# A change to a kernel

A Trainium2 kernel in raw Bass. Each change is traced through the code before it is run; then its result is given, and at the end why.

## The inputs

From the reference program:

~~~python
D_MODEL = 1024
BATCH = 1
SEQ = 512
DEPTH = 2
N_MIXERS = 2
N_SSD_LAYERS = (DEPTH + 1) // 2
N_ATTN_LAYERS = DEPTH // 2
SSD_EXPAND = 2
SSD_D_INNER = SSD_EXPAND * D_MODEL
SSD_HEADDIM = 64
SSD_HEADS = SSD_D_INNER // SSD_HEADDIM
SSD_D_STATE = 128
SSD_GROUPS = 8
SSD_HPG = SSD_HEADS // SSD_GROUPS
SSD_CONV = 5
SSD_CHUNK = 128
SSD_GN = SSD_GROUPS * SSD_D_STATE
SSD_CONV_DIM = SSD_D_INNER + 2 * SSD_GN
SSD_IN_DIM = SSD_D_INNER + SSD_CONV_DIM + 2 * SSD_HEADS
ATTN_HEADS = 8
ATTN_HEAD_DIM = 64
ATTN_V_HEAD = 2 * ATTN_HEAD_DIM
ATTN_QK_DIM = ATTN_HEADS * 2 * ATTN_HEAD_DIM
ATTN_V_DIM = ATTN_HEADS * ATTN_V_HEAD
ATTN_IN_DIM = 2 * ATTN_QK_DIM + 2 * ATTN_V_DIM
Q_BLOCK = 128
REL_BUCKETS = 32
REL_MAX_DIST = 128
RMS_EPS = 1e-6
kernel_name = "bidir_hybrid_ssd_diffattn_trunk"
_drawn_inputs = setup_inputs
def setup_inputs(seed: int = 0) -> dict:
    key = jax.random.key(seed)
    ks = jax.random.split(key, 20)
    f32 = jnp.float32
    nrm = lambda k, shape, scale: jax.random.normal(k, shape, f32) * scale
    NS, NA = N_SSD_LAYERS, N_ATTN_LAYERS
    x = jax.random.normal(ks[0], (BATCH, SEQ, D_MODEL), f32)
    norm_w = 1.0 + nrm(ks[1], (DEPTH, D_MODEL), 0.1)
    ssd_w_in = nrm(ks[2], (NS, D_MODEL, SSD_IN_DIM), D_MODEL ** -0.5)
    ssd_conv_w = nrm(ks[3], (NS, SSD_CONV, SSD_CONV_DIM), SSD_CONV ** -0.5)
    ssd_conv_b = nrm(ks[4], (NS, SSD_CONV_DIM), 0.02)
    dt0 = jnp.exp(jax.random.uniform(ks[5], (NS, 2, SSD_HEADS), f32)
                  * (math.log(0.1) - math.log(0.001)) + math.log(0.001))
    ssd_dt_bias = dt0 + jnp.log(-jnp.expm1(-dt0))
    ssd_a_log = jnp.log(jax.random.uniform(ks[6], (NS, 2, SSD_HEADS), f32, 1.0, 16.0))
    ssd_d = 1.0 + nrm(ks[7], (NS, SSD_HEADS), 0.1)
    ssd_norm_w = 1.0 + nrm(ks[8], (NS, SSD_D_INNER), 0.1)
    ssd_w_out = nrm(ks[9], (NS, SSD_D_INNER, D_MODEL), SSD_D_INNER ** -0.5)
    attn_w_in = nrm(ks[10], (NA, D_MODEL, ATTN_IN_DIM), D_MODEL ** -0.5)
    attn_q_norm = 1.0 + nrm(ks[11], (NA, ATTN_HEAD_DIM), 0.1)
    attn_k_norm = 1.0 + nrm(ks[12], (NA, ATTN_HEAD_DIM), 0.1)
    attn_lambda = nrm(ks[13], (NA, 4, ATTN_HEAD_DIM), 0.1)
    attn_subln = 1.0 + nrm(ks[14], (NA, ATTN_V_HEAD), 0.1)
    attn_w_out = nrm(ks[15], (NA, ATTN_V_DIM, D_MODEL), ATTN_V_DIM ** -0.5)
    rel_bias = nrm(ks[16], (REL_BUCKETS, ATTN_HEADS), 0.5)
    return {"x": x, "norm_w": norm_w,
            "ssd_w_in": ssd_w_in, "ssd_conv_w": ssd_conv_w, "ssd_conv_b": ssd_conv_b,
            "ssd_dt_bias": ssd_dt_bias, "ssd_a_log": ssd_a_log, "ssd_d": ssd_d,
            "ssd_norm_w": ssd_norm_w, "ssd_w_out": ssd_w_out,
            "attn_w_in": attn_w_in, "attn_q_norm": attn_q_norm, "attn_k_norm": attn_k_norm,
            "attn_lambda": attn_lambda, "attn_subln": attn_subln, "attn_w_out": attn_w_out,
            "rel_bias": rel_bias}
def setup_inputs(seed=0):
    import zlib
    import numpy as np
    out = dict(_drawn_inputs(seed))
    spreads = {}
    factors = {'attn_q_norm': 3.129, 'attn_k_norm': 3.475, 'attn_lambda': 8.0}
    for name, (base, spread) in spreads.items():
        noise = np.random.default_rng([zlib.crc32(name.encode()), seed]).standard_normal(out[name].shape)
        drawn = base * np.exp(spread * noise) if base else spread * noise
        out[name] = __import__('jax').numpy.asarray(drawn.astype(out[name].dtype))
    for name, factor in factors.items():
        out[name] = (out[name] * factor).astype(out[name].dtype)
    return out
~~~

## The kernel

This version passes the check below. Parts that the changes do not touch are left out, as marked.

~~~python
import math
from contextlib import ExitStack
from typing import NamedTuple
import numpy as np
import concourse.bass as bass
from concourse import mybir
F32 = mybir.dt.float32
F32R = mybir.dt.float32r
ALU = mybir.AluOpType
ACT = mybir.ActivationFunctionType
AXX = mybir.AxisListType.X
ds = bass.ds
P = 128
L = 512
NC = L // P
D = 1024
KT = D // P
# ... lines 18 to 32 left out
AH = 8
SEG = 128
UPH = KT // 2
U_O1 = UNITS_SSD
U_AT = U_O1 + UNITS_O1
U_O2 = U_AT + AH * UPH
U_END = U_O2 + 2 * (AH // 2)
# ... lines 40 to 44 left out
PC_W, PC_B, PC_NS, PC_N0, PC_N1, PC_D = 0, TAPS * CT, TAPS * CT + CT, TAPS * CT + CT + GT, \
    TAPS * CT + CT + GT + KT, TAPS * CT + CT + GT + 2 * KT
# ... lines 47 to 67 left out
def fixed(u):
    return Unit(0, RING, u)
# ... lines 70 to 78 left out
def build(nc, x, norm_w, ssd_w_in, ssd_conv_w, ssd_conv_b, ssd_dt_bias, ssd_a_log, ssd_d,
# ... lines 80 to 82 left out
    with stack:
# ... lines 84 to 90 left out
        hn_hi = sb("hn_hi", [P, KT, L], F32R)
        hn_lo = sb("hn_lo", [P, KT, L], F32R)
        par = sb("par", [P, PC_END])
        ident = sb("ident", [P, P])
# ... lines 95 to 153 left out
        bank = [stack.enter_context(nc.psum_tensor(f"bank{i}", [P, L], F32)) for i in range(8)]
# ... lines 155 to 158 left out
        par_in, par_in_p, bc_in, dtw_in, rel_in = sem("par_in"), sem("par_in_p"), sem("bc_in"), sem("dtw_in"), sem("rel_in")
        consts, par_fix, par_t, par_done = sem("consts"), sem("par_fix"), sem("par_t"), sem("par_done")
        ss_done, ms_done, rstd_done, hn_nat, hn_half = (
            sem("ss_done"), sem("ms_done"), sem("rstd_done"), sem("hn_nat"), sem("hn_half"))
        hn_t, hn_hi_done, hn_done = sem("hn_t"), sem("hn_hi_done"), sem("hn_done")
# ... lines 164 to 171 left out
        hi_done, lo_done, unit_done = sem("hi_done"), sem("lo_done"), sem("unit_done")
# ... lines 173 to 181 left out
        gs_hi, gs_done, ssq_mm, ssq_sb, rstdy, xres_in, h_half = (
            sem("gs_hi"), sem("gs_done"), sem("ssq_mm"), sem("ssq_sb"), sem("rstdy"), sem("xres_in"), sem("h_half"))
# ... lines 184 to 187 left out
        qkvz_in, qk_sqd, qk_ms, qk_rs, qk_ready, tqk_done, qk_hi, qk_lo = (
            sem("qkvz_in"), sem("qk_sqd"), sem("qk_ms"), sem("qk_rs"), sem("qk_ready"), sem("tqk_done"),
# ... lines 190 to 219 left out
        w_raw_k = [w_raw[:, s, :].rearrange("p (k n) -> p k n", k=KT) for s in range(RING)]
# ... lines 221 to 227 left out
        stage = x_nat[:, :, :].rearrange("p c w -> p (c w)")
# ... lines 229 to 232 left out
        par_rows = ((stage[:, 0:P], cw[0:P, :]),
                    (stage[0:32, P:2 * P], cw[P:P + 32, :]),
                    (stage[32:64, P:2 * P], ssd_conv_b.rearrange("a (t c) -> (a t) c", c=P)),
                    (stage[64:80, P:2 * P], ssd_norm_w.rearrange("a (t c) -> (a t) c", c=P)),
                    (stage[80:96, P:2 * P], norm_w.rearrange("a (t c) -> (a t) c", c=P)),
                    (stage[96:112, 2 * P:2 * P + 2], ssd_d.rearrange("a (t c) -> (a t) c", c=2)))
# ... lines 239 to 241 left out
        dtw_two = w_hi[:, 3, :].rearrange("p (k t n) -> p k t n", k=KT, t=2)
        dtw_raw = w_raw[:, 3, 0:KT * 2 * HEADS].rearrange("p (k n) -> p k n", k=KT)
# ... lines 244 to 292 left out
        def _(sp):
# ... lines 294 to 306 left out
            sp.dma_start(w_raw[:, 3, 0:KT * 2 * HEADS].rearrange("p (k n) -> p k n", k=KT),
# ... lines 308 to 332 left out
            for n in range(UNITS_O1):
# ... lines 334 to 337 left out
                out_load(fixed(U_O1 + n), wout, *divmod(n, UNITS_O1 // 2))
# ... lines 339 to 367 left out
            for n in range(UPH * 2):
                if n % UPH == 0:
                    load_bias(3, n // UPH)
                out_load(fixed(U_O2 + n), awout, *O2_UNITS[n])
# ... lines 372 to 378 left out
        def _(pool):
            own = Own(pool, own_p)
            for dst, src in par_rows[3:]:
                pool.dma_start(dst, src).then_inc(par_in_p, 16)
# ... lines 383 to 386 left out
            own(nc.gpsimd.memset(ident[:, :], 0.0))
            nc.gpsimd.affine_select(out=ident[:, :], in_=ident[:, :], compare_op=ALU.not_equal, fill=1.0,
# ... lines 389 to 394 left out
            nc.gpsimd.tensor_tensor(fold[:, :], ident[:, 0:2 * HEADS], ident[:, 2 * HEADS:P], ALU.add)
# ... lines 396 to 406 left out
            def split_lo(u):
                s = u.slot
                pool.wait_ge(hi_done, u.u + 1)
                nc.gpsimd.tensor_tensor(w_lo[:, s, :], w_raw[:, s, :], f32(w_hi[:, s, :]), ALU.subtract)\
                    .then_inc(lo_done, 1)
# ... lines 412 to 417 left out
            for n in range(AHEAD):
                split_lo(fixed(n))
# ... lines 420 to 445 left out
                    pool.wait_ge(sq_in, g * 2 + j + 1)
                    nc.gpsimd.tensor_tensor(sq_acc[:, :], sq_acc[:, :], sq[:, j, :], ALU.add).then_inc(sq_done, 1)
                    pool.wait_ge(sq_done, g * 2 + j + 1)
            def ssd_iteration(m, half, slots=range(SLOTS), scan=True):
                last_g = isinstance(m, int) and m * 2 + half == GROUPS - 1
                for slot in range(SLOTS):
                    if slot == 0 and last_g:
                        scale_x_dec(GROUPS - 1)
                    if slot in slots:
                        if slot == 0 and last_g:
                            pool.wait_ge(gs_done, 4)
                        split_lo(ssd_unit(m, half, slot).plus(AHEAD))
                    if scan and slot == 0 and not last_g:
                        scale_x_dec(m * 2 + half)
                    if scan and slot > 3 and slot in slots:
                        mask_rows(m * 2 + 1 + half, range(2 * slot - 8, 2 * slot - 6))
                    if scan and slot == 2 and not (isinstance(m, int) and m * 2 + half == 0):
                        squares(m * 2 + half - 1)
            ssd_iteration(-1, 1, range(2, 5), scan=False)
            pool.wait_ge(rows_in, 32)
            for r in range(2):
                pair_ = rows[:, r::HPG, :].rearrange("p d (c n) -> p d c n", c=NC)
                nc.gpsimd.tensor_tensor(pair_, pair_, below[:, :, :].unsqueeze(2).to_broadcast([P, 2, NC, P]),
                                        ALU.add).then_inc(mask_first, 1)
            ssd_iteration(-1, 1, range(5, 6), scan=False)
            ssd_iteration(0, 0)
            ssd_iteration(0, 1)
            with pool.Fori(1, 3) as m:
                ssd_iteration(m, 0)
                ssd_iteration(m, 1)
            ssd_iteration(3, 0)
            ssd_iteration(3, 1, range(2))
            for n in range(UNITS_O1):
                if n == 6:
                    squares(GROUPS - 1)
                split_lo(fixed(U_O1 + n + AHEAD))
                if n == 1:
                    bias_table()
                if n == 6:
                    pool.wait_ge(ssq_sb, 1)
                    power(small[:, 16:20], small[:, 12:16], NC).then_inc(rstdy, 1)
            pool.wait_ge(h_ms, 1)
            power(small[:, 36:40], small[:, 32:36], NC).then_inc(h_rstd, 1)
            def head_norm_squares(a):
                pool.wait_ge(qkvz_in, a * NC + NC)
                nc.gpsimd.tensor_tensor(qk_sq[:, :, :], qkvz[:, :, 0:2 * SEG], qkvz[:, :, 0:2 * SEG],
                                        ALU.mult).then_inc(qk_sqd, 1)
            def stage_ops(m, half, s, has):
                it = m * 2 + 2 + half
                if s == 1:
                    if has(1):
                        pool.wait_ge(qk_ms, it)
                        power(stat[:, 16:32], stat[:, 0:16], 4 * NC).then_inc(qk_rs, 1)
                par_ = (half + 1) % 2
                if s == 3:
                    if has(3):
                        pool.wait_ge(o_ms, it - 2)
                        power(stat[:, 52:56], stat[:, 48:52], NC).then_inc(o_rs, 1)
                    if has(1):
                        pool.wait_ge(v_hi_done, it)
                        nc.gpsimd.tensor_tensor(v_lo[:, par_, :, :], qkvz[:, :, 2 * SEG:3 * SEG],
                                                f32(v_hi[:, par_, :, :]), ALU.subtract).then_inc(v_lo_done, 1)
            def head_iteration(m, half, it=None):
                def has(back):
                    return it is None or 0 <= it - back < AH
                for s in range(8):
                    if s == 0 and has(1):
                        head_norm_squares(m * 2 + 1 + half)
                    if s % 2 == 0:
                        split_lo(head_unit(m, half, s // 2).plus(AHEAD))
                    stage_ops(m, half, s, has)
            for it in range(4):
                head_iteration(it // 2 - 1, it % 2, it)
            with pool.Fori(1, 3) as m:
                head_iteration(m, 0)
                head_iteration(m, 1)
            head_norm_squares(AH - 1)
            pool.wait_ge(qk_ms, AH)
            power(stat[:, 16:32], stat[:, 0:16], 4 * NC).then_inc(qk_rs, 1)
            pool.wait_ge(qk_ready, AH)
            split_lo(fixed(U_O2 + 3))
            def o_power(hd):
                pool.wait_ge(o_ms, hd + 1)
                power(stat[:, 52:56], stat[:, 48:52], NC).then_inc(o_rs, 1)
            def add_partial(n, c):
                pool.wait_ge(part_in, n + 1)
                part = out_sb[:, c, 0:512]
                nc.gpsimd.tensor_tensor(part, part, partial[c], ALU.add).then_inc(part_done, 1)
            o_power(AH - 3)
            pool.wait_ge(v_hi_done, AH)
            nc.gpsimd.tensor_tensor(v_lo[:, 1, :, :], qkvz[:, :, 2 * SEG:3 * SEG], f32(v_hi[:, 1, :, :]),
                                    ALU.subtract).then_inc(v_lo_done, 1)
            split_lo(fixed(U_O2 + 4))
            for c in range(NC):
                add_partial(c, c)
            split_lo(fixed(U_O2 + 5))
            o_power(AH - 2)
            split_lo(fixed(U_O2 + 6))
            split_lo(fixed(U_O2 + 7))
            o_power(AH - 1)
            pool.wait_ge(part_done, NC)
            add_partial(NC, NC - 1)
        @block.scalar
        def _(act):
            own = Own(act, own_a)
            def split_hi(u):
                s = u.slot
                act.wait_ge(raw_in[s], u.loaded)
                after(act, unit_done, u.plus(1 - RING).u)
                if isinstance(u.m, int) and u.u == 3:
                    act.wait_ge(dt_mm, 1)
                nc.scalar.copy(w_hi[:, s, :], w_raw[:, s, :]).then_inc(hi_done, 1)
            for dst, src in par_rows[:3]:
                act.dma_start(dst, src).then_inc(par_in, 16)
            for c in range(NC):
                act.wait_ge(x_in[c], 16)
                nc.scalar.activation(junk[c], xs[:, c, :], ACT.Square, accum_out=small[:, c:c + 1])\
                    .then_inc(ss_done, 1)
            act.wait_ge(rstd_done, 3)
            nc.scalar.mul(xs[:, 2, 0:512], xs[:, 2, 0:512], small[:, 10:11]).then_inc(hn_half, 1)
            split_hi(fixed(0))
            act.wait_ge(par_done, 1)
            for k in range(KT):
                act.wait_ge(hn_t, k + 1)
                nc.scalar.activation(hn_hi[:, k, :], bank[k][:, :], ACT.Copy,
                                     scale=par[:, PC_N0 + k:PC_N0 + k + 1]).then_inc(hn_hi_done, 1)
                if k == 1:
                    act.dma_start(bias64[:, 0, :],
# ... lines 574 to 582 left out
            for n in range(1, AHEAD):
                split_hi(fixed(n))
            act.wait_ge(bc_in, 32)
            act.wait_ge(hn_done, KT)
            nc.scalar.activation(a_part, bias64[:, 1, :], ACT.Exp).then_inc(sp_a, 1)
            split_hi(fixed(AHEAD))
# ... lines 589 to 593 left out
            def evacuate(m, half, slot):
# ... lines 595 to 597 left out
                act.wait_ge(unit_done, u.u + 1)
# ... lines 599 to 671 left out
            def gated_hi(t):
                if t == 0:
                    act.wait_ge(unit_done, UNITS_SSD)
                act.wait_ge(g_done, t + 1)
                after(act, gs_done, t - KT + 1)
                dst = hn_hi[:, t, :] if t < KT else oT_hi[:, t - KT, :]
                nc.scalar.activation(dst, gT[:, t, :], ACT.Copy,
                                     scale=par[:, PC_NS + t:PC_NS + t + 1]).then_inc(gs_hi, 1)
            def ssd_iteration(m, half, slots=range(SLOTS), scan=True):
                last_g = isinstance(m, int) and m * 2 + half == GROUPS - 1
                for slot in range(SLOTS):
# ... lines 683 to 689 left out
                    elif slot in slots:
                        split_hi(ssd_unit(m, half, slot).plus(AHEAD))
# ... lines 692 to 696 left out
                    if slot == 1 and last_g:
                        split_hi(ssd_unit(m, half, slot).plus(AHEAD))
# ... lines 699 to 712 left out
            split_hi(ssd_unit(-1, 1, 3).plus(AHEAD))
# ... lines 714 to 726 left out
            split_hi(ssd_unit(-1, 1, 4).plus(AHEAD))
# ... lines 728 to 737 left out
            for n in range(UNITS_O1):
# ... lines 739 to 742 left out
                split_hi(fixed(U_O1 + n + AHEAD))
                if n == 0:
                    copy_state(GROUPS - 1)
                if n == 12:
                    act.wait_ge(unit_done, U_O1 + 12)
# ... lines 748 to 756 left out
            for k in range(NC, KT):
# ... lines 758 to 773 left out
            def stage_ops(m, half, s, has):
# ... lines 775 to 817 left out
                if s == 7:
                    if has(0):
                        if not (isinstance(it, int) and it == 0):
                            act.wait_ge(unit_done, it * UPH + (U_AT + UPH))
# ... lines 822 to 824 left out
                        for c in range(NC):
                            if isinstance(it, int) and it == 0 and c < NC - 1:
                                act.wait_ge(row_mm, c + 1)
                            elif isinstance(it, int) and it == 0:
                                act.wait_ge(unit_done, U_AT + UPH)
# ... lines 830 to 834 left out
            def head_iteration(m, half, it=None):
                def has(back):
                    return it is None or 0 <= it - back < AH
                for s in range(8):
                    if s % 2 == 0:
                        split_hi(head_unit(m, half, s // 2).plus(AHEAD))
# ... lines 841 to 856 left out
            def partial_sum(c):
                if c < NC - 1:
                    act.wait_ge(part_mm, c + 1)
                else:
                    act.wait_ge(unit_done, U_O2 + 3)
                nc.scalar.copy(partial[c], bank[c][:, :]).then_inc(part_in, 1)
            split_hi(fixed(U_O2 + 3))
            o_copy(AH - 3)
            act.wait_ge(qkvz_in, AH * NC)
            nc.scalar.copy(v_hi[:, 1, :, :], qkvz[:, :, 2 * SEG:3 * SEG]).then_inc(v_hi_done, 1)
            act.wait_ge(gate_done, AH - 1)
            nc.scalar.activation(ztan[:, :, :], qkvz[:, :, 3 * SEG:4 * SEG], ACT.Tanh, scale=0.5).then_inc(ztan_done, 1)
            o_square(AH - 3)
            probs_hi(AH - 2, 1)
            exps(AH - 2, 2, 0)
            probs_hi(AH - 2, 2)
            exps(AH - 2, 3, 0)
            act.wait_ge(s_done, (AH - 1) * 2 * NC)
            act.wait_ge(tqk_done, AH * 2 - 1)
            nc.scalar.activation(qT_hi[:, 0, :], bank[4][:, :], ACT.Copy, scale=chan[:, 3:4]).then_inc(qk_hi, 1)
            act.wait_ge(tqk_done, AH * 2)
            nc.scalar.copy(qT_hi[:, 1, :], bank[5][:, :]).then_inc(qk_hi, 1)
            o_hi(AH - 3)
            probs_hi(AH - 2, 3)
            partial_sum(0)
            partial_sum(1)
            exps(AH - 1, 0, 1)
            act.wait_ge(gate_t, 1)
            nc.scalar.activation(gate_ch, bank[7][:, :], ACT.Copy, scale=chan[:, 2:3]).then_inc(gate_in, 1)
            partial_sum(2)
            partial_sum(3)
            split_hi(fixed(U_O2 + 4))
            exps(AH - 1, 1, 1)
            o_copy(AH - 2)
            probs_hi(AH - 1, 0)
            split_hi(fixed(U_O2 + 5))
            o_square(AH - 2)
            probs_hi(AH - 1, 1)
            exps(AH - 1, 2, 1)
            split_hi(fixed(U_O2 + 6))
            o_hi(AH - 2)
            probs_hi(AH - 1, 2)
            exps(AH - 1, 3, 1)
            split_hi(fixed(U_O2 + 7))
            probs_hi(AH - 1, 3)
            act.wait_ge(u_done, 1)
            nc.scalar.copy(oT_hi[:, AH - 1, :], u_last).then_inc(ot_hi, 1)
            nc.scalar.activation(o_chan[:, :], bank[7][:, :], ACT.Square).then_inc(o_sqd, 1)
            act.wait_ge(k6_mm, NC)
            act.wait_ge(part_done, NC)
            nc.scalar.copy(partial[NC - 1], bank[4 + NC - 1][:, :]).then_inc(part_in, 1)
        @block.vector
        def _(dve):
            own = Own(dve, own_v)
            V = nc.vector
            def mean_square(c):
                dve.wait_ge(ss_done, c + 1)
                V.tensor_scalar(small[:, 4 + c:5 + c], small[:, c:c + 1], 1.0 / D, EPS, ALU.mult, ALU.add)\
                    .then_inc(ms_done, 1)
            def normalise(c, a=0, b=D):
                dve.wait_ge(rstd_done, c + 1)
                V.tensor_scalar(xs[:, c, a:b], xs[:, c, a:b], small[:, 8 + c:9 + c], None, ALU.mult)\
                    .then_inc(hn_nat, 1)
            mean_square(0)
            mean_square(1)
            normalise(0)
            dve.wait_ge(par_in_p, 48)
            V.tensor_copy(stage[96:112, P:2 * P].rearrange("p (a b) -> p a b", a=2),
                          stage[96:112, 2 * P:2 * P + 2].unsqueeze(2).to_broadcast([16, 2, HD]))\
                .then_inc(par_fix, 1)
            mean_square(2)
            normalise(1)
            dve.wait_ge(par_t, 1)
            V.tensor_scalar(par[:, 0:PC_N0], bank[7][:, 0:PC_N0], 0.5, None, ALU.mult)
            V.tensor_copy(par[:, PC_N0:PC_END], bank[7][:, PC_N0:PC_END]).then_inc(par_done, 1)
            mean_square(3)
            normalise(3, 0, 512)
            normalise(2, 512)
            normalise(3, 512)
            dve.wait_ge(par_done, 1)
            for k in range(KT):
                dve.wait_ge(hn_hi_done, k + 1)
                V.scalar_tensor_tensor(hn_lo[:, k, :], bank[k][:, :], par[:, PC_N0 + k:PC_N0 + k + 1],
                                       f32(hn_hi[:, k, :]), ALU.mult, ALU.subtract).then_inc(hn_done, 1)
# ... lines 941 to 1060 left out
            def gated_lo(t):
                dve.wait_ge(gs_hi, t + 1)
                hi, lo = (hn_hi[:, t, :], hn_lo[:, t, :]) if t < KT else (oT_hi[:, t - KT, :], oT_lo[:, t - KT, :])
                V.scalar_tensor_tensor(lo, gT[:, t, :], par[:, PC_NS + t:PC_NS + t + 1], f32(hi),
                                       ALU.mult, ALU.subtract).then_inc(gs_done, 1)
# ... lines 1066 to 1136 left out
            for hf in range(2):
                dve.wait_ge(unit_done, U_O1 + (hf + 1) * UNITS_O1 // 2)
# ... lines 1139 to 1148 left out
            for k in range(NC, KT):
# ... lines 1150 to 1173 left out
            def combine(hd, q, par_):
                dve.wait_ge(e_done, (hd * NC + q) * 2 + 2)
                after(dve, t_done, hd * NC + q - 1)
                total = stat[:, SUM0 + par_ * NC + q:SUM0 + par_ * NC + q + 1]
                own(V.reciprocal(stat[:, 45:46], stat[:, 41:42]))
                own(V.tensor_scalar(stat[:, 46:47], stat[:, 45:46], total, neg_lam, ALU.mult, ALU.mult))
                V.scalar_tensor_tensor(am[:, q % 2, :], ex[:, 1, :], stat[:, 46:47], ex[:, 0, :],
                                       ALU.mult, ALU.add).then_inc(a_done, 1)
# ... lines 1182 to 1185 left out
            def stage_ops(m, half, s, has):
# ... lines 1187 to 1196 left out
                if s == 2:
                    if has(2):
                        combine(it - 2, 2, two)
                        probs_lo(it - 2, 1)
                        biased(it - 2, 3, two)
                    if has(1):
# ... lines 1203 to 1205 left out
                        V.tensor_tensor(qk, qk, stat[:, 16:32].rearrange("p (c s) -> p c s", c=NC)
                                        .unsqueeze(3).to_broadcast([P, NC, 4, HD]), ALU.mult).then_inc(qk_ready, 1)
                if s == 3:
# ... lines 1209 to 1215 left out
                    if has(2):
                        combine(it - 2, 3, two)
# ... lines 1218 to 1241 left out
                if s == 6:
                    if has(1):
                        combine(it - 1, 0, one)
# ... lines 1245 to 1253 left out
                if s == 7 and has(1):
                    combine(it - 1, 1, one)
# ... lines 1256 to 1264 left out
                head_iteration(it // 2 - 1, it % 2, it)
            OWN_H = 2 * (4 * (1 + 2) + 2)
            with dve.Fori(1, 3) as m:
                own.enter(m - 1, OWN_H)
                head_iteration(m, 0)
                head_iteration(m, 1)
            own.leave(2)
            def o_sums(hd, par_):
                total = stat[:, SUM0 + par_ * NC:SUM0 + (par_ + 1) * NC]
                V.scalar_tensor_tensor(stat[:, 88:92], total, EPS, total, ALU.mult, ALU.mult)
                dve.wait_ge(o_sqd, hd + 1)
                own(V.reduce_sum(stat[:, 56:60], o_sq[:, :, :], axis=AXX))
                V.scalar_tensor_tensor(stat[:, 48:52], stat[:, 56:60], 1.0 / SEG, stat[:, 88:92],
                                       ALU.mult, ALU.add).then_inc(o_ms, 1)
            def o_gated(hd, par_):
                dve.wait_ge(o_rs, hd + 1)
                dve.wait_ge(ot_done, hd)
                for c in range(NC):
                    ins = V.scalar_tensor_tensor(o_nat[:, c, :], bank[7][:, c * SEG:(c + 1) * SEG],
                                                 stat[:, 52 + c:53 + c], gate[:, par_, c, :], ALU.mult, ALU.mult)
                ins.then_inc(og_done, 1)
            def o_lo(hd):
                dve.wait_ge(ot_hi, hd + 1)
                V.scalar_tensor_tensor(oT_lo[:, hd, :], bank[7][:, :], chan[:, 2:3], f32(oT_hi[:, hd, :]),
                                       ALU.mult, ALU.subtract).then_inc(ot_lo, 1)
            dve.wait_ge(qk_sqd, AH)
            own(V.reduce_sum(stat[:, 64:80], qk_sq[:, :, :].rearrange("p c (s n) -> p (c s) n", n=HD), axis=AXX))
            V.tensor_scalar(stat[:, 0:16], stat[:, 64:80], 1.0 / HD, EPS, ALU.mult, ALU.add).then_inc(qk_ms, 1)
            dve.wait_ge(ztan_done, AH)
            V.scalar_tensor_tensor(ztan[:, :, :], ztan[:, :, :], 1.0, qkvz[:, :, 3 * SEG:4 * SEG],
                                   ALU.add, ALU.mult).then_inc(gate_done, 1)
            biased(AH - 2, 2, 0)
            qk = qkvz[:, :, 0:2 * SEG].rearrange("p c (s n) -> p c s n", n=HD)
            dve.wait_ge(qk_rs, AH)
            V.tensor_tensor(qk, qk, stat[:, 16:32].rearrange("p (c s) -> p c s", c=NC)
                            .unsqueeze(3).to_broadcast([P, NC, 4, HD]), ALU.mult).then_inc(qk_ready, 1)
            probs_lo(AH - 2, 1)
            o_sums(AH - 3, 1)
            combine(AH - 2, 2, 0)
            biased(AH - 2, 3, 0)
            probs_lo(AH - 2, 2)
            o_gated(AH - 3, 1)
            combine(AH - 2, 3, 0)
            dve.wait_ge(qk_hi, AH * 2 - 1)
            V.scalar_tensor_tensor(qT_lo[:, 0, :], bank[4][:, :], chan[:, 3:4], f32(qT_hi[:, 0, :]),
                                   ALU.mult, ALU.subtract).then_inc(qk_lo, 1)
            dve.wait_ge(qk_hi, AH * 2)
            V.tensor_tensor(qT_lo[:, 1, :], bank[5][:, :], f32(qT_hi[:, 1, :]), ALU.subtract).then_inc(qk_lo, 1)
            o_lo(AH - 3)
            dve.wait_ge(bias_in[1], 16 * AH // 2)
            biased(AH - 1, 0, 1)
            probs_lo(AH - 2, 3)
            combine(AH - 1, 0, 1)
            biased(AH - 1, 1, 1)
            combine(AH - 1, 1, 1)
            probs_lo(AH - 1, 0)
            biased(AH - 1, 2, 1)
            o_sums(AH - 2, 0)
            probs_lo(AH - 1, 1)
            combine(AH - 1, 2, 1)
            o_gated(AH - 2, 0)
            biased(AH - 1, 3, 1)
            o_lo(AH - 2)
            probs_lo(AH - 1, 2)
            combine(AH - 1, 3, 1)
            probs_lo(AH - 1, 3)
            total = stat[:, SUM0 + NC:SUM0 + 2 * NC]
            V.scalar_tensor_tensor(stat[:, 88:92], total, EPS, total, ALU.mult, ALU.mult)
            for c in range(NC):
                part = out_sb[:, c, 512:1024]
                dve.wait_ge(hf1_mm, c + 1)
                V.tensor_tensor(part, bank[c][:, :], part, ALU.add).then_inc(hf1_in, 1)
            dve.wait_ge(pv_done, AH)
            dve.wait_ge(gate_in, 1)
            V.tensor_tensor(u_last, bank[7][:, :], gate_ch, ALU.mult).then_inc(u_done, 1)
# ... lines 1340 to 1345 left out
            dve.wait_ge(u_done, 1)
            dve.wait_ge(ot_hi, AH)
            V.tensor_tensor(oT_lo[:, AH - 1, :], u_last, f32(oT_hi[:, AH - 1, :]), ALU.subtract).then_inc(ot_lo, 1)
            add_k6(1)
            add_k6(2)
            dve.wait_ge(osq_mm, 1)
            V.scalar_tensor_tensor(stat[:, 48:52], bank[3][:, 0:NC], 1.0 / SEG, stat[:, 88:92],
                                   ALU.mult, ALU.add).then_inc(o_ms, 1)
            dve.wait_ge(o_rs, AH)
            for hf in (1, 0):
                for c in range(NC):
                    dve.wait_ge(out_mm, (1 - hf) * NC + c + 1)
                    if hf == 0 and c < NC - 1:
                        dve.wait_ge(k6_in, c + 1)
                    elif hf == 0:
                        dve.wait_ge(part_done, NC + 1)
                    else:
                        dve.wait_ge(hf1_in, c + 1)
                    part = out_sb[:, c, hf * 512:hf * 512 + 512]
                    V.scalar_tensor_tensor(part, bank[4 - 4 * hf + c][:, :], stat[:, 52 + c:53 + c], part,
                                           ALU.mult, ALU.add).then_inc(res_done, 1)
        @block.tensor
        def _(pe):
            T = nc.tensor
            passes = ((0, 0), (0, 1), (1, 0))
            def product(dst, a, b, first, last):
                for n, (i, j) in enumerate(passes):
                    ins = T.matmul(dst, a[i], b[j], start=first and n == 0, stop=last and n == 2)
                return ins
            def col(pair_, k, c):
                return tuple(t[:, k, c * P:(c + 1) * P] for t in pair_)
            hn = (hn_hi, hn_lo)
            pe.wait_ge(consts, 1)
            for _ in range(20):
                T.transpose(bank[6][:, 0:P], ident[:, :], ident[:, :])
            pe.wait_ge(consts, 2)
            pe.wait_ge(par_in, 48)
            pe.wait_ge(par_in_p, 48)
            pe.wait_ge(par_fix, 1)
            T.transpose(bank[7][:, 0:P], stage[:, 0:P], ident[:, :])
            T.transpose(bank[7][:, P:P + 112], stage[0:112, P:2 * P], ident[0:112, 0:112]).then_inc(par_t, 1)
            def x_columns(c, ks):
                for k in ks:
                    ins = T.transpose(bank[k][:, c * P:(c + 1) * P], xs[:, c, k * P:(k + 1) * P], ident[:, :])
                    if c == NC - 1:
                        ins.then_inc(hn_t, 1)
            pe.wait_ge(hn_nat, 1)
            x_columns(0, range(KT - 1))
            pe.wait_ge(hn_nat, 2)
            x_columns(1, range(KT - 1))
            pe.wait_ge(par_done, 1)
            x_columns(0, (KT - 1,))
            x_columns(1, (KT - 1,))
            pe.wait_ge(hn_half, 1)
            x_columns(2, range(KT // 2))
            pe.wait_ge(hn_nat, 3)
            x_columns(3, range(KT // 2))
            pe.wait_ge(hn_nat, 4)
            x_columns(2, range(KT // 2, KT))
            pe.wait_ge(hn_nat, 5)
            x_columns(3, range(KT // 2, KT))
            pe.wait_ge(hi_done, 1)
            def x0_high(k):
                pe.wait_ge(hn_hi_done, k + 1)
                T.matmul(bank[0][:, :], w_hi[:, 0, k * P:(k + 1) * P], hn_hi[:, k, :], start=k == 0, stop=False)
            def x0_low(k):
                pe.wait_ge(hn_done, k + 1)
                T.matmul(bank[0][:, :], w_hi[:, 0, k * P:(k + 1) * P], hn_lo[:, k, :], start=False, stop=False)
            pe.wait_ge(hn_done, 1)
            x0_high(0)
            x0_low(0)
            x0_high(1)
            x0_high(2)
            x0_low(1)
            pe.wait_ge(dtw_lo, 1)
            for k in range(KT):
                T.matmul(bank[1][:, :], w_hi[:, 3, k * P:(k + 1) * P], hn_hi[:, k, :], start=k == 0, stop=False)
                pe.wait_ge(hn_done, k + 1)
                ins = T.matmul(bank[1][:, :], w_hi[:, 3, k * P:(k + 1) * P], hn_lo[:, k, :],
                               start=False, stop=k == KT - 1)
                if k == KT - 1:
                    ins.then_inc(dt_mm, 1)
                if k + 3 < KT:
                    x0_high(k + 3)
            def dt_columns():
                pe.wait_ge(dt_sb, 1)
                for c in range(NC):
                    ins = T.matmul(bank[3][:, c * 2 * HEADS:(c + 1) * 2 * HEADS], tmp[:, c * P:(c + 1) * P],
                                   fold[:, :], start=True, stop=True)
                ins.then_inc(dt_t, 1)
            def acs_sums():
                pe.wait_ge(sp_v, 3)
                for d, mask in enumerate((upto, from_)):
                    T.matmul(bank[6][:, d * P:(d + 1) * P], mask[:, :], da[:, :, d, :], start=True, stop=True)
                T.matmul(bank[6][:, 256:512], ones[:, :], flat(da), start=True, stop=True).then_inc(acs_mm, 1)
            def acs_columns():
                pe.wait_ge(acs_sb, 1)
                for c in range(NC):
                    ins = T.transpose(bank[5][0:2 * HEADS, c * P:(c + 1) * P],
                                      acs[:, c, :, :].rearrange("p d n -> p (d n)"), ident[:, :])
                ins.then_inc(acs_t, 1)
            def project(m, half, slot, at=None, between=None):
                u = ssd_unit(m, half, slot)
                pe.wait_ge(lo_done, u.u + 1)
                if slot == 0:
                    after(pe, off_used, (m * 2 + half) * 4)
                    if isinstance(m, int) and m == 0 and half == 0:
                        pe.wait_ge(erows_sb, 1)
# ... lines 1454 to 1457 left out
                for k in range(KT):
                    w = tuple(t[:, u.slot, k * P:(k + 1) * P] for t in (w_hi, w_lo))
                    ins = product(conv_bank(m, half, slot)[:, :], w, (hn_hi[:, k, :], hn_lo[:, k, :]), k == 0, k == KT - 1)
                    if k == at:
                        between()
                ins.then_inc(unit_done, 1)
            def scan_ops(g, slot, half):
                last_g = isinstance(g, int) and g == GROUPS - 1
                if slot == 0:
# ... lines 1467 to 1471 left out
                    for i in range(2):
                        for c in (2 * i, 2 * i + 1):
                            for j in range(2):
                                ins = T.transpose(bank[2 + i][:, (c % 2) * GW + j * P:(c % 2) * GW + (j + 1) * P],
                                                  xT[:, half, j, c * P:(c + 1) * P], ident[:, :])
                        ins.then_inc(tr_done, 1)
                if slot == 1:
# ... lines 1479 to 1482 left out
                    for c in range(NC):
                        ins = T.transpose(bt_bank(g)[:, c * P:(c + 1) * P], BT[:, c * P:(c + 1) * P], ident[:, :])
                    ins.then_inc(tr_done, 1)
                    for c in range(NC):
                        ins = T.matmul(bank[5][:, c * P:(c + 1) * P], BT[:, c * P:(c + 1) * P],
                                       CTr[:, c * P:(c + 1) * P], start=True, stop=True)
                    ins.then_inc(tr_done, 1)
                if slot == 2:
# ... lines 1491 to 1497 left out
                    for k in range(3):
                        b = bank[state_banks(g)[k]]
                        for d, (c, i) in enumerate(((k, k), (3 - k, 2 - k))):
                            ins = T.matmul(b[:, d * GW:(d + 1) * GW], B_nat[:, c, :], x_dec[:, d, i, :],
                                           start=True, stop=True)
                        ins.then_inc(st_done, 1)
                if slot == 3:
# ... lines 1505 to 1508 left out
                    for j in range(2):
                        for c in range(NC):
                            for i in range(2):
                                r = 2 * j + i
                                ins = T.matmul(bank[6 + j][i * HD:(i + 1) * HD, c * P:(c + 1) * P],
# ... lines 1514 to 1517 left out
                if slot == 3 or slot == 4 and last_g:
                    pe.wait_ge(prev_done, g + 1)
                    pe.wait_ge(prev1_in, g + 1)
                    for n in range(4) if not last_g else range(2) if slot == 3 else range(2, 4):
# ... lines 1522 to 1524 left out
                        for k in range(3):
                            c = (k + 1, 2 - k)[d]
                            ins = T.matmul(b[:, c * P:(c + 1) * P], prev[:, k, d, j * P:(j + 1) * P],
                                           CTr[:, c * P:(c + 1) * P], start=True, stop=True)
                        ins.then_inc(off_done, 1)
            def out_half(u, first_bank, kp, last, ready=None):
# ... lines 1531 to 1537 left out
                ins.then_inc(unit_done, 1)
            def out_first(u):
                w = tuple(t[:, u.slot, 0:512] for t in (w_hi, w_lo))
                pe.wait_ge(gs_hi, 1)
                for c in (0, 2, 3, 1):
                    if c == 1:
                        pe.wait_ge(silu_done, UNITS_SSD)
                    for j in range(2):
                        T.matmul(bank[c][:, :], gated(0, c)[0], w[j], start=j == 0, stop=False)
                pe.wait_ge(gs_done, 1)
                for c in range(NC):
                    T.matmul(bank[c][:, :], gated(0, c)[1], w[0], start=False, stop=False)
                pe.wait_ge(gs_done, 2)
# ... lines 1551 to 1553 left out
                ins.then_inc(unit_done, 1)
            def gated(k, c):
                return col(hn, k, c) if k < KT else col((oT_hi, oT_lo), k - KT, c)
            def out_unit(n):
                hf, kp = divmod(n, UNITS_O1 // 2)
                u = fixed(U_O1 + n)
# ... lines 1560 to 1566 left out
                else:
                    out_half(u, 4 * hf, kp, kp == UNITS_O1 // 2 - 1, ready=gs_done if hf == 0 else None)
            def next_t(k):
                for c in range(NC):
                    ins = T.transpose(bank[k][:, c * P:(c + 1) * P], h[:, c, k * P:(k + 1) * P], ident[:, :])
# ... lines 1572 to 1582 left out
            for k in (2, 3, 4, 5, 6, 7, 0, 1):
                if k > 1:
                    x0_low(k)
                ins = T.matmul(bank[0][:, :], w_lo[:, 0, k * P:(k + 1) * P], hn_hi[:, k, :],
# ... lines 1587 to 1589 left out
            ins.then_inc(unit_done, 1)
# ... lines 1591 to 1600 left out
            for n in range(SLOTS - 2, UNITS_O1):
                out_unit(n)
                if n == 6:
                    pe.wait_ge(sq_done, 2 * GROUPS)
                    for c in range(NC):
                        ins = T.matmul(bank[4][:, c:c + 1], sq_acc[:, c * P:(c + 1) * P], ones[:, 0:1],
# ... lines 1607 to 1613 left out
            def head_unit_part(u, it_free, p, kk):
# ... lines 1615 to 1618 left out
                for c in range(NC):
                    if k == 0:
                        after(pe, qkvz_in, it_free + c + 1)
                    ins = product(bank[c][:, :], col(hn, k, c), w, k == 0, k == KT - 1)
                if kk == 1:
                    ins.then_inc(unit_done, 1)
            def first_rows(u):
                pe.wait_ge(lo_done, u.u + 1)
                for c in range(NC):
                    for kk in range(2):
                        w = tuple(t[:, u.slot, kk * 512:kk * 512 + 512] for t in (w_hi, w_lo))
                        ins = product(bank[c][:, :], col(hn, KT - 2 + kk, c), w, False, kk == 1)
                    ins.then_inc(row_mm if c < NC - 1 else unit_done, 1)
# ... lines 1632 to 1655 left out
            def probs_t(hd, q):
                pe.wait_ge(a_done, hd * NC + q + 1)
                after(pe, at_lo, hd * NC + q)
                for c in range(NC):
                    ins = T.transpose(bank[6][:, c * P:(c + 1) * P], am[:, q % 2, c * P:(c + 1) * P], ident[:, :])
# ... lines 1661 to 1669 left out
            def o_natural(hd):
                pe.wait_ge(o_copied, hd + 1)
                for c in range(NC):
                    ins = T.transpose(bank[7][:, c * P:(c + 1) * P], o_chan[:, c * P:(c + 1) * P], ident[:, :])
                ins.then_inc(o_back, 1)
            def o_channels(hd):
                pe.wait_ge(og_done, hd + 1)
                for c in range(NC):
                    ins = T.transpose(bank[7][:, c * P:(c + 1) * P], o_nat[:, c, :], ident[:, :])
                ins.then_inc(ot_done, 1)
            def qk_channels(hd):
                pe.wait_ge(qk_ready, hd + 1)
                after(pe, smax, hd * NC)
                for j in range(2):
                    for c in range(NC):
                        ins = T.transpose(bank[4 + j][:, c * P:(c + 1) * P],
                                          qkvz[:, c, j * SEG:(j + 1) * SEG], ident[:, :])
# ... lines 1687 to 1713 left out
            def out2(n, kk, rows_, done=None):
                hf, kp = O2_UNITS[n]
                u = fixed(U_O2 + n)
                k = 2 * kp + kk
                pe.wait_ge(lo_done, u.u + 1)
                pe.wait_ge(ot_lo, k + 1)
                w = tuple(t[:, u.slot, kk * 512:kk * 512 + 512] for t in (w_hi, w_lo))
                if n == 0 and kk == 0:
                    pe.wait_ge(qkvz_in, AH * NC)
                for c in rows_:
                    if n == 3 and kk == 0:
                        pe.wait_ge(part_in, c + 1)
                    ins = product(bank[(4 if n == 6 else 0) + c][:, :], col((oT_hi, oT_lo), k, c), w,
                                  k in (0, AH - 1) or n == 6, k >= AH - 2 or (n == 2 and kk == 1))
                if done is not None:
                    ins.then_inc(done, 1)
            every = range(NC)
            def head_iteration(m, half, it=None):
                def has(back):
                    return it is None or 0 <= it - back < AH
                for s in range(8):
                    if it == 0 and s == 4:
                        pe.wait_ge(hT_lo, KT)
                    if it == 0 and s > 5:
                        if s == 6:
                            first_rows(head_unit(m, half, 3))
                    else:
                        head_unit_part(head_unit(m, half, s // 2), (m * 2 + 1 + half) * NC, s // 2, s % 2)
                    if it == 0 and s == 1:
                        pe.wait_ge(h_half, 2 * NC)
                        for k in range(NC, KT):
                            next_t(k)
                    stage_ops(m, half, s, has)
            for it in range(4):
                head_iteration(it // 2 - 1, it % 2, it)
            with pe.Fori(1, 3) as m:
                head_iteration(m, 0)
                head_iteration(m, 1)
            out2(0, 0, every)
            out2(0, 1, every, unit_done)
            scores(AH - 2, 2)
            o_natural(AH - 3)
            probs_t(AH - 2, 1)
            out2(1, 0, every)
            out2(1, 1, (0, 1))
            scores(AH - 2, 3)
            probs_t(AH - 2, 2)
            out2(1, 1, (2, 3), unit_done)
            qk_channels(AH - 1)
            out2(2, 0, every)
            o_channels(AH - 3)
            probs_t(AH - 2, 3)
            scores(AH - 1, 0)
            out2(2, 1, (0,), part_mm)
            out2(2, 1, (1,), part_mm)
            pe.wait_ge(gate_done, AH)
            for c in every:
                ins = T.transpose(bank[7][:, c * P:(c + 1) * P], ztan[:, c, :], ident[:, :])
            ins.then_inc(gate_t, 1)
            out2(2, 1, (2,), part_mm)
            out2(2, 1, (3,), unit_done)
            scores(AH - 1, 1)
            pe.wait_ge(gate_in, 1)
            values(AH - 2, 0)
            probs_t(AH - 1, 0)
            out2(3, 0, every)
            out2(3, 1, every, unit_done)
            scores(AH - 1, 2)
            o_natural(AH - 2)
            probs_t(AH - 1, 1)
            out2(4, 0, every)
            out2(4, 1, every, unit_done)
            scores(AH - 1, 3)
            o_channels(AH - 2)
            probs_t(AH - 1, 2)
            out2(5, 0, every)
            out2(5, 1, every)
            probs_t(AH - 1, 3)
            for c in every:
                out2(7, 0, (c,), hf1_mm)
            values(AH - 1, 1)
            pe.wait_ge(smax, AH * NC)
            out2(6, 0, (0,), k6_mm)
            out2(6, 0, (1,), k6_mm)
            out2(6, 0, (2,), k6_mm)
            pe.wait_ge(o_sqd, AH)
            out2(6, 0, (3,), k6_mm)
            pe.wait_ge(hf1_in, NC)
            for c in every:
                ins = T.matmul(bank[3][:, c:c + 1], o_chan[:, c * P:(c + 1) * P], ones[:, 0:1], start=True, stop=True)
            ins.then_inc(osq_mm, 1)
            for c in every:
                if c == NC - 1:
                    pe.wait_ge(o_ms, AH)
                out2(7, 1, (c,), out_mm)
            for c in every:
# ... lines 1810 to 1813 left out
                out2(6, 1, (c,), out_mm)
# ... lines 1815 to 1832 left out
~~~

## The check

Each version is built for the chip and then run in the instruction-level simulator with its race detector on. The run must end, and the outputs must be finite and agree with the reference within bounds. A version can fail by a data race, a semaphore race, a deadlock, NaN or inf, wrong values, a read of memory that it has not written, or a refusal by the build. The simulator fills memory that was never written with NaN and refuses most reads of bytes that still belong to an earlier tile.

## Change 1, to the kernel above

~~~diff
--- before.py
+++ after.py
@@ -1379,11 +1379,6 @@
             for _ in range(20):
                 T.transpose(bank[6][:, 0:P], ident[:, :], ident[:, :])
             pe.wait_ge(consts, 2)
-            pe.wait_ge(par_in, 48)
-            pe.wait_ge(par_in_p, 48)
-            pe.wait_ge(par_fix, 1)
-            T.transpose(bank[7][:, 0:P], stage[:, 0:P], ident[:, :])
-            T.transpose(bank[7][:, P:P + 112], stage[0:112, P:2 * P], ident[0:112, 0:112]).then_inc(par_t, 1)
             def x_columns(c, ks):
                 for k in ks:
                     ins = T.transpose(bank[k][:, c * P:(c + 1) * P], xs[:, c, k * P:(k + 1) * P], ident[:, :])
@@ -1391,6 +1386,11 @@
                         ins.then_inc(hn_t, 1)
             pe.wait_ge(hn_nat, 1)
             x_columns(0, range(KT - 1))
+            pe.wait_ge(par_in, 48)
+            pe.wait_ge(par_in_p, 48)
+            pe.wait_ge(par_fix, 1)
+            T.transpose(bank[7][:, 0:P], stage[:, 0:P], ident[:, :])
+            T.transpose(bank[7][:, P:P + 112], stage[0:112, P:2 * P], ident[0:112, 0:112]).then_inc(par_t, 1)
             pe.wait_ge(hn_nat, 2)
             x_columns(1, range(KT - 1))
             pe.wait_ge(par_done, 1)
@@ -1411,10 +1411,9 @@
             def x0_low(k):
                 pe.wait_ge(hn_done, k + 1)
                 T.matmul(bank[0][:, :], w_hi[:, 0, k * P:(k + 1) * P], hn_lo[:, k, :], start=False, stop=False)
-            pe.wait_ge(hn_done, 1)
             x0_high(0)
+            x0_high(1)
             x0_low(0)
-            x0_high(1)
             x0_high(2)
             x0_low(1)
             pe.wait_ge(dtw_lo, 1)
~~~

### Trace

1. The diff, in order.
 - Hunk 1 removes from before `x_columns` the waits on `par_in`, `par_in_p`, `par_fix` and the two parameter transposes into `bank[7]`, the second of which increments `par_t`.
 - Hunk 2 puts those same five lines after `x_columns(0, range(KT - 1))` and before `pe.wait_ge(hn_nat, 2)`.
 - Hunk 3 removes `pe.wait_ge(hn_done, 1)` ahead of `x0_high(0)` and exchanges `x0_high(1)` and `x0_low(0)`. It touches `bank[0]`, `w_hi` slot 0, `hn_hi`, `hn_lo`, and the semaphores `hn_hi_done` and `hn_done`.

2. Can the move in hunks 1 and 2 form a cycle? The tensor queue now needs `hn_nat` >= 1 before it can produce `par_t`. The vector queue runs `mean_square(0)`, `mean_square(1)`, `normalise(0)` (`hn_nat` becomes 1), the copy that raises `par_fix`, `mean_square(2)`, `normalise(1)` (`hn_nat` becomes 2), and only then `dve.wait_ge(par_t, 1)`. Both `hn_nat` = 1 and `par_fix` = 1 come before that wait. The scalar queue issues the `par_in` DMAs first and waits for `par_done` only after its `hn_half` multiply and `split_hi(fixed(0))`. The printed lines contain no cycle.

3. Does the earlier `x_columns(0, range(KT - 1))` collide with the parameter transposes? With KT = 8 it writes `bank[0]` to `bank[6]`, columns 0 to 127. The parameters use `bank[7]`. Column tile k = 7 is still written after `pe.wait_ge(par_done, 1)`, which follows both vector reads of `bank[7]`. Bank 6 was written by the 20 warm-up transposes from the same engine, and matmuls there complete in program order. The move leaves the contents of bank 7 safe.

4. Do the moved reads keep their guards? `stage[:, 0:P]` and `stage[0:112, P:2 * P]` are read after `par_in` 48, `par_in_p` 48 and `par_fix` 1, all three moved together with the transposes. `ident` still follows `consts` 2. Later writers of `stage` lie in left-out lines, and nothing is concluded about them.

5. Counts on the x columns: `hn_nat` reaches 5 through normalise(0), (1), (3, first half), (2, second half), (3, second half). The PE waits for 1, 2, 3, 4, 5 in that order, unchanged. `hn_t` rises once per k at c = 3, to 8.

6. Now hunk 3. Who uses `bank[0]` after its last transpose, c = 3, k = 0?
 - Scalar reads it: `nc.scalar.activation(hn_hi[:, k, :], bank[k][:, :], ...)` at k = 0, raising `hn_hi_done` to 1.
 - Vector reads it: `V.scalar_tensor_tensor(hn_lo[:, k, :], bank[k][:, :], ...)` at k = 0, after `dve.wait_ge(hn_hi_done, k + 1)`, raising `hn_done` to 1.
 - The PE overwrites it in `x0_high(0)` with `start=True` over all 512 columns.

7. What orders the overwrite after the vector read? `x0_high(0)` waits only for `hn_hi_done` >= 1. The preceding wait is `pe.wait_ge(hi_done, 1)`, raised by the scalar engine's `split_hi(fixed(0))`, before its `hn_hi` loop. Neither implies anything about the vector read. `hn_nat` 5 comes from vector instructions issued before the `hn_lo` loop, and `par_done` does too. The removed `hn_done` >= 1 was the only printed line covering it.

8. Does the wait in `x0_low(0)` close the gap? It waits for `hn_done` >= 1, but stands after both `x0_high(0)` and `x0_high(1)`, so the write to bank 0 is already issued. The vector read and the PE write are both released by the same event, `hn_hi_done` = 1, so they start together. The Trainium skill's PSUM page says two engines on one bank and quadrant at once raise a collision and that colliding reads return wrong data. Here they even touch the same bytes.

9. Is `x0_high(1)` itself sound? It waits for `hn_hi_done` >= 2, reads `hn_hi[:, 1, :]` and accumulates into bank 0. It repeats the unordered write against the k = 0 vector read if that is still running. Its order against `x0_low(0)` does not alter the sum's terms, and `start` is only true for k = 0.

10. Other banks: the dt products write `bank[1]` after `x0_low(1)`, which waits for `hn_done` >= 2, so the vector read of bank 1 has ended. Step 7's gap is confined to bank 0.

11. Weighing: a deadlock has no support, and the bank 7 move is ordered. The unordered pair on `bank[0]`, vector read at k = 0 against `x0_high(0)`, exists on every schedule, and it is met before any output could be compared. Wrong values in `hn_lo` could follow, but a race detector should report the pair first. The forecast is a data race.

Verdict before the run: it fails with a data race (chance of passing: 3 in 100).

### Result

The version failed with a data race.

~~~text
PsumBankConflict: PSUM bank conflict (core 0): PE WRITE(bank0) and the earlier DVE READ(bank0) both use PSUM bank 0, partitions 0-31, and nothing orders them: the earlier instruction is DVE instruction #13 and engine PE is only synchronized with DVE instructions through #12.
Prior Instruction I-3064 : DVE TensorScalarPtr wait:S[hn_hi_done]>=1 out=[dt.float32r@hn_lo_set:[[4096, 128], [1, 512]]] in=[dt.float32@bank0_set:[[512, 128], [1, 512]], dt.float32@par_set+208:[[240, 128], [1, 1]], dt.float32@hn_hi_set:[[4096, 128], [1, 512]]] op0=AluOpType.mult reverse0=False op1=AluOpType.subtract reverse1=False apply_transpose=False is_tensor_scalar_addr=False is_scalar_tensor_tensor=True is_tensor_tensor_scan=False negate_second_output=False  update:S[hn_done]++1
Current Instruction I-5076 :  PE Matmult wait:S[hn_hi_done]>=1 out=[dt.float32@bank0_set:[[512, 128], [1, 512]]] in=[dt.float32r@hn_hi_set:[[4096, 128], [1, 512]], dt.float32r@w_hi_set:[[4096, 128], [1, 128]]] start_tensor_calc=True stop_tensor_calc=False tile_size=(128, 128) tile_position=(0, 0) 
~~~

## Trying a fix

Step 7 already found this fault. DVE instruction #13 is the k = 0 read of bank0 that raises hn_done to 1; PE is synchronized only through #12. Matmult I-5076, which waits for hn_hi_done >= 1, is x0_high(0), so the removed hn_done wait must return before it.

~~~diff
--- before.py
+++ after.py
@@ -1412,4 +1412,5 @@
                 pe.wait_ge(hn_done, k + 1)
                 T.matmul(bank[0][:, :], w_hi[:, 0, k * P:(k + 1) * P], hn_lo[:, k, :], start=False, stop=False)
+            pe.wait_ge(hn_done, 1)
             x0_high(0)
             x0_high(1)
~~~

The restored wait holds the start=True write until the k = 0 vector read has completed, and all later PE writes to bank 0 follow it in the tensor queue. No cycle appears, since that read needs only par_done, hn_t and hn_hi_done, none of which depends on x0_high. The moved parameter transposes and the order x0_high(1), x0_low(0) stay. The remaining risk is a second fault in left-out lines, such as a user of stage, which looks small. Chance of passing: 94 in 100.

The patched version passed the check.

The run confirms that the restored wait clears the race with the moved parameter transposes and the `x0_high(1)`, `x0_low(0)` exchange kept, though neither was run alone; the patched version was not run on a chip. The patch cures the fault and gives up only the removed wait. The forecast's "needs only `par_done`, `hn_t` and `hn_hi_done`" is false: the read also queues behind `normalise(3, 512)`, which needs `rstd_done` >= 4. The finding of no cycle stands, because `hn_t` >= 1 already requires that count. Its remark on users of `stage` is a guess.

## Why change 1 failed

The deciding rule comes from the message: two engines on one PSUM bank and the same partitions need an order. Before the change, `pe.wait_ge(hn_done, 1)` ahead of `x0_high(0)` supplied it through the reader's completion increment; the order of `x0_low(0)` and `x0_high(1)` protected nothing here.

The Trainium skill's PSUM page says such an overlap on a chip raises `PSUM_COLLISION` and that colliding reads mostly get wrong data.

The trace in hindsight. The forecast was right and step 7 decided it. Step 8 is false in "both released by the same event, `hn_hi_done` = 1, so they start together": before `x0_high(0)` the PE also needs `hn_nat` >= 5, the four k = 4 to 7 transposes of `x_columns(3, ...)` and `hi_done`, and the vector read also queues behind `normalise(3, 512)` and the `par_done` wait. They are unordered, not simultaneous. Step 4 left later writers of `stage` to unprinted lines; the patched version keeps the moved transposes and passed to the end, so the check found no fault there and no hang from the move, in agreement with step 2.

To carry over. When a wait before a matmul is removed or moved later, list every other engine's access to that PSUM bank on the same partitions that may still be running, and check that some remaining wait, directly or through a chain of waits, orders the matmul after the completion of each, since a wait on one reader (`hn_hi_done`) does not cover a second (`hn_done`).
